# A change to a kernel

A Trainium2 kernel in Tile. Each change is traced through the code before it is run; then its result is given, and at the end why.

## The inputs

From the reference program:

~~~python
D_MODEL = 1024
BATCH = 1
SEQ = 512
DEPTH = 2
CHUNK = 64
D_RWKV = D_MODEL // 2
HEAD_SIZE = 64
N_HEADS = D_RWKV // HEAD_SIZE
D_DECAY_LORA = max(32, int(round(1.8 * D_MODEL ** 0.5 / 32)) * 32)
D_AAA_LORA = max(32, int(round(1.8 * D_MODEL ** 0.5 / 32)) * 32)
D_MV_LORA = max(32, int(round(0.7 * D_MODEL ** 0.5 / 32)) * 32)
D_GATE_LORA = max(32, int(round(0.6 * D_MODEL ** 0.8 / 32)) * 32)
D_POOL = D_MODEL // 2
POOL_WINDOWS = (2, 4, 8, 16)
N_POOL_GROUPS = len(POOL_WINDOWS)
POOL_GROUP = D_POOL // N_POOL_GROUPS
D_FF = ((8 * D_MODEL // 3 + 255) // 256) * 256
N_SHIFT = 3 * D_RWKV + D_DECAY_LORA + D_AAA_LORA + D_GATE_LORA
N_IN = N_SHIFT + D_POOL + 2 * D_MODEL
N_MOD = 6 * D_MODEL
EPS_RMS = 1e-6
EPS_GN = 64e-5
kernel_name = "hybrid_rwkv7_multipool_adaln_trunk"
_drawn_inputs = setup_inputs
def setup_inputs(seed: int = 0) -> dict:
    key = jax.random.key(seed)
    ks = iter(jax.random.split(key, 32))
    f32 = jnp.float32
    def nrm(shape, s):
        return jax.random.normal(next(ks), shape, f32) * s
    def uni(shape, lo, hi):
        return jax.random.uniform(next(ks), shape, f32, lo, hi)
    L, Lv = DEPTH, DEPTH - 1
    return {
        "x": nrm((BATCH, SEQ, D_MODEL), 1.0),
        "c": nrm((BATCH, D_MODEL), 1.0),
        "ada_w": nrm((L, D_MODEL, N_MOD), 0.5 * D_MODEL ** -0.5),
        "ada_b": nrm((L, N_MOD), 0.1),
        "norm1_g": 1.0 + nrm((L, D_MODEL), 0.1),
        "w_in": nrm((L, D_MODEL, N_IN), D_MODEL ** -0.5),
        "v_down": nrm((Lv, D_MODEL, D_MV_LORA), D_MODEL ** -0.5),
        "mu_shift": uni((L, N_SHIFT), 0.0, 1.0),
        "mu_v": uni((Lv, D_MV_LORA), 0.0, 1.0),
        "w0": uni((L, D_RWKV), -6.0, -1.0),
        "w_up": nrm((L, D_DECAY_LORA, D_RWKV), 0.5 * D_DECAY_LORA ** -0.5),
        "a0": nrm((L, D_RWKV), 0.1),
        "a_up": nrm((L, D_AAA_LORA, D_RWKV), 0.5 * D_AAA_LORA ** -0.5),
        "v0": nrm((Lv, D_RWKV), 0.1),
        "v_up": nrm((Lv, D_MV_LORA, D_RWKV), 0.5 * D_MV_LORA ** -0.5),
        "g_up": nrm((L, D_GATE_LORA, D_RWKV), D_GATE_LORA ** -0.5),
        "k_k": 0.85 + nrm((L, D_RWKV), 0.05),
        "k_a": 1.0 + nrm((L, D_RWKV), 0.05),
        "r_k": nrm((L, N_HEADS, HEAD_SIZE), 0.1),
        "lnx_g": 1.0 + nrm((L, D_RWKV), 0.1),
        "lnx_b": nrm((L, D_RWKV), 0.02),
        "pool_w": nrm((L, N_POOL_GROUPS, POOL_GROUP, POOL_GROUP), POOL_GROUP ** -0.5),
        "pool_scale": 1.0 + nrm((L, D_POOL), 0.1),
        "proj_a": nrm((L, D_RWKV, D_MODEL), D_RWKV ** -0.5),
        "proj_b": nrm((L, D_POOL, D_MODEL), D_POOL ** -0.5),
        "w_out": nrm((L, D_MODEL, D_MODEL), D_MODEL ** -0.5),
        "norm2_g": 1.0 + nrm((L, D_MODEL), 0.1),
        "w_gu": nrm((L, D_MODEL, 2 * D_FF), D_MODEL ** -0.5),
        "w_down": nrm((L, D_FF, D_MODEL), D_FF ** -0.5),
        "final_g": 1.0 + nrm((D_MODEL,), 0.1),
    }
def setup_inputs(seed=0):
    import zlib
    import numpy as np
    out = dict(_drawn_inputs(seed))
    spreads = {}
    factors = {'v_down': 2.925,
     'mu_v': 6.544,
     'w_up': 8.0,
     'a0': 8.0,
     'v0': 8.0,
     'v_up': 2.981,
     'k_k': 5.308,
     'k_a': 5.143,
     'lnx_g': 4.264,
     'lnx_b': 8.0}
    for name, (base, spread) in spreads.items():
        noise = np.random.default_rng([zlib.crc32(name.encode()), seed]).standard_normal(out[name].shape)
        drawn = base * np.exp(spread * noise) if base else spread * noise
        out[name] = __import__('jax').numpy.asarray(drawn.astype(out[name].dtype))
    for name, factor in factors.items():
        out[name] = (out[name] * factor).astype(out[name].dtype)
    return out
~~~

## The kernel

This version passes the check below. Parts that the changes do not touch are left out, as marked.

~~~python
import itertools
import math
from contextlib import ExitStack
import numpy as np
import concourse.bacc as bacc
import concourse.bass as bass
import concourse.tile as tile
from concourse import mybir
from concourse.bass_utils import run_bass_kernel_spmd
F32 = mybir.dt.float32
F32R = mybir.dt.float32r
AF = mybir.ActivationFunctionType
ALU = mybir.AluOpType
PSUM = bass.MemoryType.PSUM
DRAM = bass.MemoryType.DRAM
P = 128
D = 1024
S = 512
L = 2
KC = D // P
FF = 2816
FC = FF // P
NJ = 4
C = 64
NC_ = S // C
N_SHIFT = 1824
N_POOL = 512
WINDOWS = (2, 4, 8, 16)
PAD = 16
DECAY = math.exp(-0.5)
EPS_RMS = 1e-6
EPS_GN = 64e-5
O_R, O_K, O_V, O_WL, O_GL = 0, 512, 1024, 1536, 1664
LORA, GL, GV, POOL0, KRV0, GATE0 = 0, 1, 2, 3, 7, 19
N_CH = 35
COLS = {}
def _layout():
    at = 0
    for l in range(L):
        for name, n in (
            ("ada_b", 48), ("norm1_g", 8), ("mu", 15), ("w0", 4), ("a0", 4), ("v0", 4),
            ("k_k", 4), ("k_a", 4), ("r_k", 4), ("lnx_g", 4), ("lnx_b", 4),
            ("pool_scale", 4), ("norm2_g", 8),
        ):
            COLS[name, l] = at
            at += n
    COLS["final_g"] = at
    return at + 8
N_COLS = _layout()
PARS = [(0, slice(0, C), slice(C, P)), (1, slice(C, P), slice(0, C))]
SOME = (1, 1)
NORM = (16, 4)
EARLY = (3, 6, 6, 6)
FIRST = 3
SLOT = (
    ((8, True, 1), (8, True, 1), (8, True, 1)),
    (
        (0, False, 0), (3, True, 0), (3, False, 1), (2, False, 0), (4, True, 1), (3, False, 0), (3, False, 1),
        (4, True, 0), (1, False, 0), (1, False, 0),
    ),
)
SOLVE = (51, 2)
CHAIN = (1, 2, 1, 1)
ALL = slice(0, S)
HALVES = (slice(0, S // 2), slice(S // 2, S))
CST = {"ident": (0, 128), "block": (128, 128), "mask": (256, 128), "reset": (384, 512), "count": (896, 64)}
N_CST = 960
def constants():
    cst = np.zeros((P, N_CST), np.float32)
    p = np.arange(P)
    cst[:, 0:128] = np.eye(P)
    cst[:, 128:256] = (p[:, None] // C) == (p[None, :] // C)
    s, t = (p % C)[:, None], np.arange(C)[None, :]
    cst[:, 256:320] = s < t
    cst[:, 320:384] = s <= t
    cst[:, 384:896] = (np.arange(S) % C != 0)[None, :]
    for g, w in enumerate(WINDOWS):
        cst[:, 896 + 16 * g : 912 + 16 * g] = (1.0 / np.minimum(np.arange(1, 17), w))[None, :]
    return cst
class Trunk:
    def __init__(self, ctx, tc, a, out):
        self.ctx, self.tc, self.nc, self.a, self.out = ctx, tc, tc.nc, a, out
        self.pinned, self.last, self.by_dma = False, None, False
        self.third, self.turn, self.ahead = None, 0, 1
        nc = self.nc
        pool = lambda **k: ctx.enter_context(self.pool(**k))
        self.const = pool(name="const", bufs=1)
        self.wraw = pool(name="wraw", bufs=3)
        self.whl = pool(name="whl", bufs=2)
# ... lines 90 to 92 left out
        self.cst = self.const.tile([P, N_CST], F32, name="cst")
        self.cols = self.const.tile([P, N_COLS], F32, name="cols")
        self.ones = self.const.tile([P, P], F32, name="ones")
        self.mean = self.const.tile([P, 1], F32, name="mean")
        self.eps = self.const.tile([P, 2], F32, name="eps")
        self.mods = [self.const.tile([P, 48], F32, name=f"mods{l}") for l in range(L)]
        self.gsc = [self.const.tile([P, 16], F32, name=f"gsc{l}") for l in range(L)]
        self.omm = [self.const.tile([P, 15], F32, name=f"omm{l}") for l in range(L)]
        self.omka = [self.const.tile([P, 4], F32, name=f"omka{l}") for l in range(L)]
        self.xs = [self.dram.tile([P, S], F32, name=f"xs{k}") for k in range(KC)]
        self.vf = [self.dram.tile([P, S], F32, name=f"vf{j}") for j in range(NJ)]
    def pool(self, **k):
        if "space" in k:
            return self.tc.tile_pool(**k)
        return self.tc.tile_pool(reuse_waits="tile", **k)
    def c(self, name):
        at, n = CST[name]
        return self.cst[:, at : at + n]
    def col(self, key, i, rows=slice(0, P)):
        at = COLS[key] + i
        return self.cols[rows, at : at + 1]
    def acc(self):
        return self.psum.tile([P, S], F32, tag="acc", name="acc")
    def m(self):
        return self.psum.tile([P, S], F32, tag="m", name="m")
    def weights(self, src, engine=None, pool=None):
        nc = self.nc
        raw = self.wraw.tile([P, 1024], F32, tag="raw", name="raw")
        nc.sync.dma_start(raw, src)
        if pool is None:
            pool = self.whl
            if self.third is not None:
                self.turn = (self.turn + 1) % 3
                pool = self.whl if self.turn else self.third
        hi = pool.tile([P, 1024], F32R, tag="whi", name="whi")
        lo = pool.tile([P, 1024], F32R, tag="wlo", name="wlo")
        nc.scalar.copy(hi, raw)
        if self.by_dma:
            nc.scalar.activation(lo, raw, AF.Copy, scale=-1.0)
            nc.gpsimd.dma_start(lo, src, accum_op=ALU.add)
        else:
            nc.vector.tensor_tensor(lo, raw, hi.bitcast(F32), ALU.subtract)
        return hi, lo
    def weights_in(self, l, i, engine=None, pool=None):
        if i != GV:
            return self.weights(self.a["w_in"][l, i], engine, pool)
        nc = self.nc
        raw = self.wraw.tile([P, 1024], F32, tag="raw", name="raw")
        nc.sync.dma_start(raw, self.a["w_in"][l, i])
        both = (pool or self.whl).tile([P, 1024], F32R, tag="whi", name="whi")
        cut = lambda t, at: t.rearrange("p (k n) -> p k n", n=P)[:, :, at : at + C]
        nc.scalar.copy(cut(both, 0), cut(raw, 0))
        (engine or nc.vector).tensor_tensor(cut(both, C), cut(raw, C), cut(both, 0).bitcast(F32), ALU.subtract)
        return both, None
    def mm(self, *args, transpose=False, **k):
        tensor = self.nc.tensor
        i = (tensor.transpose if transpose else tensor.matmul)(*args, **k).ins
        if self.pinned and self.last:
            order = mybir.DependencyInfo(mybir.DependencyClass.NoSync, mybir.DependencyReason.DATA)
            self.tc.add_manual_dep(i, self.last.name, order, reason="order")
        self.last = i
    def block(self, ps, w, i, hi, lo, start, stop):
        if w[1] is None:
            passes = [(ps, P, hi), (ps[0:C], C, lo)]
            for n, (o, m, x) in enumerate(passes if start else passes[::-1]):
                self.mm(o, w[0][:, i * P : i * P + m], x, start=start and n == 0, stop=stop and n == 1)
            return
        wh, wl = w[0][:, i * P : (i + 1) * P], w[1][:, i * P : (i + 1) * P]
        self.mm(ps, wh, hi, start=start, stop=False)
        self.mm(ps, wh, lo, start=False, stop=False)
        self.mm(ps, wl, hi, start=False, stop=stop)
    def split(self, hi, lo, x, engine=None):
        nc = self.nc
        nc.scalar.copy(hi, x)
        (engine or nc.vector).tensor_tensor(lo, x, hi.bitcast(F32), ALU.subtract)
    def rows(self, l, i, pool=None):
        raw = (pool or self.wraw).tile([P, 1024], F32, tag="raw", name="raw")
        self.nc.sync.dma_start(raw, self.a["ada"][l, i])
        return raw
    def modulation(self, l, which, raws=None):
        nc = self.nc
        b = COLS["ada_b", l]
        for i in which:
            raw = raws[i] if raws else self.rows(l, i)
            nc.vector.tensor_tensor_reduce(
                out=raw, in0=raw, in1=self.cact, scale=1.0, scalar=self.cols[:, b + i : b + i + 1],
                op0=ALU.mult, op1=ALU.add, accum_out=self.mods[l][:, i : i + 1],
            )
    def some(self, n):
        for _ in range(n):
            if self.todo:
                l, i = self.todo.pop(0)
                self.modulation(l, [i])
    def gains(self, l, which, lo=0, hi=KC):
        nc = self.nc
        g = COLS[("norm1_g", "norm2_g")[which], l]
        at = 24 * which + 8
        nc.vector.scalar_tensor_tensor(
            out=self.gsc[l][:, 8 * which + lo : 8 * which + hi], in0=self.mods[l][:, at + lo : at + hi],
            scalar=1.0, in1=self.cols[:, g + lo : g + hi], op0=ALU.add, op1=ALU.mult,
        )
    def start(self):
        nc, a = self.nc, self.a
        self.cact = self.const.tile([P, D], F32, name="cact")
        nc.sync.dma_start(self.cact, a["c"].partition_broadcast(P))
        nc.sync.dma_start(self.cols, a["cols"])
        nc.sync.dma_start(self.cst, a["cst"])
        nc.gpsimd.memset(self.ones, 1.0)
        nc.gpsimd.memset(self.mean, 1.0 / D)
        nc.gpsimd.memset(self.eps[:, 0:1], EPS_RMS)
        nc.gpsimd.memset(self.eps[:, 1:2], EPS_GN)
        nc.scalar.activation(self.cact, self.cact, AF.Silu)
        self.sqrt_soon()
        for l in range(L):
            k = COLS["k_a", l]
            m = COLS["mu", l]
            nc.gpsimd.tensor_scalar(
                self.omm[l], self.cols[:, m : m + 15], -1.0, 1.0, ALU.mult, ALU.add
            )
            nc.gpsimd.tensor_scalar(
                self.omka[l], self.cols[:, k : k + 4], -1.0, 1.0, ALU.mult, ALU.add
            )
    def sqrt_soon(self):
        t = self.const.tile([P, 2], F32, tag="soon", name="soon")
        self.tc.keep_in_program_order(self.nc.scalar.activation(t, self.eps, AF.Sqrt))
    def square(self, x, k, hs):
        nc = self.nc
        if k == 0:
            self.ssum = self.tmp.tile([P, S], F32, tag="ssum", name="ssum", bufs=1)
            nc.scalar.activation(self.ssum[:, hs], x[:, hs], AF.Square)
        else:
            sq = self.tmp.tile([P, S], F32, tag="sq", name="sq", bufs=2)
            nc.scalar.activation(sq[:, hs], x[:, hs], AF.Square)
            nc.vector.tensor_tensor(self.ssum[:, hs], self.ssum[:, hs], sq[:, hs], ALU.add)
    def rstd(self, hs, between=lambda: None):
        nc = self.nc
        n = (hs.stop - hs.start) // P
        st = self.m()
        for w in range(n):
            at = hs.start + w * P
            self.mm(st[:, w : w + 1], self.ssum[:, at : at + P], self.mean, start=True, stop=True)
        r = self.tmp.tile([P, 4], F32, tag="r4", name="r4", bufs=2)
        nc.scalar.activation(r[:, 0:n], st[:, 0:n], AF.Sqrt, bias=self.eps[:, 0:1])
        nc.vector.reciprocal(r[:, 0:n], r[:, 0:n])
        dg = self.tmp.tile([P, S], F32, tag="sq", name="dg", bufs=2)
        for w in range(n):
            nc.vector.tensor_scalar(
                dg[:, w * P : (w + 1) * P], self.c("ident"), r[:, w : w + 1], None, ALU.mult
            )
        between()
        rb = st[:, 0 : n * P]
        self.mm(rb, self.ones, dg[:, 0 : n * P], start=True, stop=True)
        return rb
    def new_h(self):
        self.h = [
            (
                self.hp.tile([P, S], F32R, tag=f"hh{k}", name="hh"),
                self.hp.tile([P, S], F32R, tag=f"hl{k}", name="hl"),
            )
            for k in range(KC)
        ]
    def modulated(self, l, which, x, rb, k, hs):
        nc = self.nc
        n = hs.stop - hs.start
        t = self.tmp.tile([P, S], F32, tag="nt", name="nt", bufs=2)[:, 0:n]
        nc.vector.tensor_tensor(t, x[:, hs], rb, ALU.mult)
        h = self.tmp.tile([P, S], F32, tag="nh", name="nh", bufs=2)[:, 0:n]
        sh = self.mods[l][:, 24 * which + k : 24 * which + k + 1]
        g = self.gsc[l][:, 8 * which + k : 8 * which + k + 1]
        self.behind = nc.vector.tensor_scalar(h, t, g, sh, ALU.mult, ALU.add)
        hi, lo = self.h[k]
        nc.scalar.copy(hi[:, hs], h)
        (nc.gpsimd if k % 2 else nc.vector).tensor_tensor(lo[:, hs], h, hi[:, hs].bitcast(F32), ALU.subtract)
    def residual(self, m, ps, l, which, x, hs):
        nc = self.nc
        at = 16 + 24 * which + m
        nc.vector.scalar_tensor_tensor(
            out=x[:, hs], in0=ps[:, hs], scalar=self.mods[l][:, at : at + 1], in1=x[:, hs],
            op0=ALU.mult, op1=ALU.add,
        )
        self.square(x, m, hs)
    def stream(self, items, bank=None):
        ws = []
        for i, (_, done) in enumerate(items):
            while len(ws) < min(len(items), i + 1 + self.ahead):
                ws.append(self.weights(*items[len(ws)][0]))
            ps = (bank or self.acc)()
            for k in range(KC):
                self.block(ps, ws[i], k, *self.h[k], k == 0, k == KC - 1)
                if k == KC - 1:
                    done(ps)
                yield
    def go(self, stream, n=None):
        while n is None or n > 0:
            if next(stream, self) is self:
                return
            n = n and n - 1
    def outer(self, banks, ws, hs):
        for k in range(KC):
            hi, lo = self.h[k]
            for ps, w in zip(banks, ws):
                self.block(ps[:, hs], w, k, hi[:, hs], lo[:, hs], k == 0, k == KC - 1)
                yield
    def banked(self, ws):
        return [self.acc() if i < 4 else self.m() for i in range(len(ws))]
    def onward(self, l, which, xs, soon, late, last):
        self.new_h()
        a, b = HALVES
        self.go(last(a))
        ws, banks = soon(), None
        self.pinned = True
        under = last(b)
        for hs in HALVES:
            self.go(under, NORM[0])
            rb = self.rstd(hs, lambda: self.go(under, NORM[1]))
            for k in range(KC):
                self.modulated(l, which, xs[k], rb, k, hs)
            self.go(under)
            if banks is None:
                ws += late()
                banks = self.banked(ws)
            under = self.outer(banks, ws, hs)
        self.go(under)
        self.pinned = False
        return banks
    def shifted(self, l, ps, mu, dst):
        nc = self.nc
        if mu == GV:
            z = self.pt("z")[0:C]
            dst = dst[0:C]
            nc.scalar.copy(z, ps[C:])
            nc.vector.tensor_tensor(z, z, ps[0:C], ALU.add)
            n, x = C, z
        else:
            n, x = P, ps
        nc.scalar.activation(dst, x, AF.Copy, scale=self.omm[l][0:n, mu : mu + 1])
        nc.vector.scalar_tensor_tensor(
            out=dst[:, 1:], in0=x[:, 0 : S - 1], scalar=self.col(("mu", l), mu, slice(0, n)), in1=dst[:, 1:],
            op0=ALU.mult, op1=ALU.add,
        )
    def loras(self, l, sm, sl):
        nc = self.nc
        sub = lambda out, x, hi: nc.vector.tensor_tensor(out, x, hi.bitcast(F32), ALU.subtract)
        raw = [self.wraw.tile([P, 1024], F32, tag="raw", name="raw") for _ in range(3)]
        nc.sync.dma_start(raw[0], self.a["wa_up"][l])
        nc.sync.dma_start(raw[1][0:96, :], self.a["gv_up"][l])
        nc.sync.dma_start(raw[2][:, 0:512], self.a["g_up"][l])
        self.wa = [sl.tile([P, n], F32R, name=f"wa{n}") for n in (1024, 512)]
        nc.scalar.copy(self.wa[0], raw[0])
# ... lines 342 to 344 left out
        self.wgv = [p.tile([96, 512], F32R, name="wgv") for p in (sm, sl)[: l + 1]]
# ... lines 346 to 349 left out
        self.wg = [sm.tile([P, 512], F32R, name=f"wg{i}") for i in range(2)]
        self.split(*self.wg, raw[2][:, 0:512])
        self.xwa = [sl.tile([P, S], F32R, name=f"xwa{i}") for i in range(2)]
        self.xgv = [p.tile([96, S], F32R, name="xgv") for p in (sm, sl)[: l + 1]]
        self.xg = [sm.tile([P, S], F32R, name=f"xg{i}") for i in range(2)]
# ... lines 355 to 372 left out
    def gate(self, j, pool):
        nc = self.nc
        js = slice(j * P, (j + 1) * P)
        ps = self.m()
        self.mm(ps, self.wgv[0][:, js], self.xgv[0], start=True, stop=False)
        for w, x in ((0, 0), (0, 1), (1, 0)):
            self.mm(ps, self.wg[w][:, js], self.xg[x], start=False, stop=(w == 1))
        g = pool.tile([P, S], F32, tag="o", name="g", bufs=2)
        nc.scalar.copy(g, ps)
        nc.sync.dma_start(self.g[:, j, :], g)
    def up(self, i, js):
        nc = self.nc
        ps = self.m()
        h = PARS[i][1]
        self.mm(
            ps, self.wa[0][:, 512 * i + js.start : 512 * i + js.stop], self.xwa[i], start=True, stop=False
        )
        self.mm(ps, self.wa[1][h, js], self.xwa[i][h], start=False, stop=True)
        return ps
    def pt(self, name):
        return self.pre.tile([P, S], F32, tag="p", name=name)
    def pooled(self, l, zs, st, fill):
        nc, tc = self.nc, self.tc
        with self.pool(name="pl", bufs=1, side="right") as pl:
            pw = pl.tile([P, 512], F32, name="pw")
            nc.sync.dma_start(pw, self.a["pool_w"][l])
            yb = []
            for g in range(4):
                ps = zs[g]
                self.some(SOME[0])
                z = pl.tile([P, PAD + S], F32, tag="z", name="z", bufs=2)
                nc.gpsimd.memset(z[:, 0:PAD], 0.0)
                nc.scalar.copy(z[:, PAD:], ps)
                s, n = z, 1
                for i in range(g + 1):
                    q = pl.tile([P, PAD + S], F32, tag="q", name="q", bufs=2)
                    o = 2 * n - 1
                    eng = nc.gpsimd if i % 2 == 0 else nc.vector
                    eng.tensor_tensor(q[:, o:], s[:, o:], s[:, o - n : PAD + S - n], ALU.add)
                    s, n = q, 2 * n
                pd = pl.tile([P, S], F32, tag="pd", name="pd", bufs=2)
# ... lines 414 to 416 left out
                hd = pl.tile([P, 16], F32, tag="hd", name="hd", bufs=2)
# ... lines 418 to 420 left out
                nc.vector.tensor_tensor(pd[:, 0:16], hd, z[:, PAD : PAD + 16], ALU.subtract)
                self.go(st, KC)
                self.go(fill, EARLY[g])
                self.gate(g, pl)
                py = self.m()
                self.mm(py, pw[:, g * P : (g + 1) * P], pd, start=True, stop=True)
                sc = self.col(("pool_scale", l), g)
                hi = pl.tile([P, S], F32R, tag=f"yh{g}", name="yh")
                lo = pl.tile([P, S], F32R, tag=f"yl{g}", name="yl")
# ... lines 430 to 432 left out
                )
                yb.append((hi, lo))
            self.pb = []
            for m in range(KC):
                if m % 2 == 0:
                    w = self.weights(self.a["proj_b"][l, m // 2])
                ps = self.acc()
                for k in range(4):
                    self.block(ps, w, 4 * (m % 2) + k, *yb[k], k == 0, k == 3)
                o = pl.tile([P, S], F32, tag="o", name="o", bufs=2)
                nc.scalar.copy(o, ps)
                d = self.dram.tile([P, S], F32, tag=f"pb{m}", name="pb")
                nc.sync.dma_start(d, o)
                self.pb.append(d)
                self.some(SOME[1])
    def sums(self, x):
        ps = self.m()
        self.mm(ps, self.c("block"), x, start=True, stop=True)
        return ps
    def front(self, l, j):
# ... lines 453 to 481 left out
        pp = pre.tile([P, NC_, C + 1], F32, tag="p", name="pp")
        nc.gpsimd.memset(pp[:, :, 0:1], 1.0)
        nc.scalar.activation(pp[:, :, 1:], lc.rearrange("p (c t) -> p c t", t=C), AF.Exp, scale=-DECAY)
        pi = lc
        nc.scalar.activation(pi, lc, AF.Exp, scale=DECAY)
        nc.gpsimd.tensor_copy(self.pc[:, j, :], pp[:, :, C])
        yield
        nc.vector.scalar_tensor_tensor(
            out=kk, in0=k, scalar=self.col(("k_k", l), j), in1=kk, op0=ALU.mult, op1=ALU.mult
        )
        nc.vector.tensor_tensor(k, k, t, ALU.mult)
        nc.gpsimd.tensor_tensor(a, a, kk, ALU.mult)
        ct = lambda x: x.rearrange("p (c t) -> p c t", t=C)
        kr = self.kr[:, j, :, :]
        nc.gpsimd.tensor_tensor(kr[:, :, 0:C], ct(kk), pp[:, :, 0:C], ALU.mult)
        nc.gpsimd.tensor_tensor(kr[:, :, C:P], ct(r), pp[:, :, 1:], ALU.mult)
        rk = t
        nc.vector.scalar_tensor_tensor(
            out=rk, in0=r, scalar=self.col(("r_k", l), j), in1=k, op0=ALU.mult, op1=ALU.mult
        )
        bk = pre.tile([P, NC_, 2, C], F32, tag="bk", name="bk", bufs=2)
# ... lines 503 to 508 left out
    def back(self, l, j):
# ... lines 510 to 512 left out
        if l == 0:
            nc.sync.dma_start(self.vf[j], v)
        else:
            d = self.pt("d")
            nc.sync.dma_start(d, self.vf[j])
            nc.gpsimd.tensor_tensor(d, d, v, ALU.subtract)
            nc.vector.tensor_tensor(d, d, sv, ALU.mult)
            nc.vector.tensor_tensor(v, v, d, ALU.add)
        bv = rk
        nc.vector.tensor_tensor(bv, ps, v, ALU.mult)
        nc.gpsimd.tensor_scalar(bv, bv, self.col(("lnx_b", l), j), None, ALU.add)
        for par, h, o in PARS:
            nc.sync.dma_start(self.bv[PARS[j % 2][1], 2 * (j // 2) + par, :], bv[h])
        yield
        mask = self.c("mask").unsqueeze(1).to_broadcast([P, 4, P])
# ... lines 528 to 565 left out
    def solve(self):
        nc, tc = self.nc, self.tc
        B = 32
        units = [(j, c) for j in range(NJ) for c in range(NC_)]
        with self.pool(name="sv", bufs=1, side="right") as sv:
            tmp = sv.tile([P, B, B], F32, name="tmp")
            A = sv.tile([P, B, B], F32, name="A")
            T = sv.tile([P, B, B], F32, name="T")
            tn = sv.tile([P, B, B], F32, name="tn")
            y1 = A
            nc.gpsimd.memset(T, 0.0)
            nc.gpsimd.memset(T.rearrange("p a b -> p (a b)")[:, 0 : B * B : B + 1], 1.0)
            quads = [
                (q // 2, slice(q * B, (q + 1) * B), slice((q % 2) * B, (q % 2 + 1) * B)) for q in range(4)
            ]
            for par, rows, t in quads:
                if t.start:
                    nc.gpsimd.memset(self.tt[rows, :, 0:B], 0.0)
                nc.vector.transpose(
                    A[rows].rearrange("p t (j c) -> p t j c", j=NJ),
# ... lines 586 to 606 left out
            below = [(slice(q * C, q * C + B), slice(q * C + B, (q + 1) * C)) for q in range(2)]
            us = lambda g: slice(16 * g, 16 * g + 16)
            for g in range(2):
                ps = self.m()
# ... lines 611 to 638 left out
    def chain(self, l, sc):
        nc = self.nc
        units = [(j, par, h, o) for j in range(NJ) for par, h, o in PARS]
        js = lambda j: slice(j * C, (j + 1) * C)
        heads = lambda ps: ps[:, 0 : NJ * C].rearrange("p (j t) -> p j t", t=C)
        hk = past = None
        read = iter(())
        for c in range(NC_):
# ... lines 647 to 653 left out
            zs = sc.tile([P, NJ * C], F32, tag="zs", name="zs", bufs=1)
# ... lines 655 to 666 left out
            if c < NC_ - 1:
# ... lines 668 to 672 left out
                hn = sc.tile([P, NJ, C], F32, tag="hn", name="hn", bufs=2)
# ... lines 674 to 678 left out
                for par, h, o in PARS:
                    nc.vector.tensor_tensor(
                        self.vt[h, :, c + 1, par, :], hn[h], pc[h].to_broadcast([C, NJ, C]), ALU.mult
                    )
                nc.gpsimd.tensor_tensor(hn, hn, pc.to_broadcast([P, NJ, C]), ALU.mult)
            if c % 2 == 0:
                y2 = self.acc().rearrange("p (c n) -> p c n", c=2)
            y = y2[:, c % 2, :]
            if c:
                for j, par, h, o in units:
                    self.mm(y[h, js(j)], self.kr[h, j, c, C:P], hk[h, j, :], start=(j == 0), stop=False)
            for j, par, h, o in units:
                self.mm(
# ... lines 692 to 703 left out
    def read(self, l, sc, c, y):
        nc = self.nc
        ts = slice(c * C, (c + 2) * C)
        b = sc.tile([P, NJ, 2 * C], F32, tag="b", name="b", bufs=2)
        nc.sync.dma_start(b, self.bv[:, :, ts])
        g = sc.tile([P, NJ, 2 * C], F32, tag="g", name="g", bufs=2)
        nc.sync.dma_start(g, self.g[:, :, ts])
        n = 2 * NJ
        st = sc.tile([P, n, 6], F32, tag="st", name="st", bufs=2)
        mv = sc.tile([P, n, 2], F32, tag="mv", name="mv", bufs=2)
# ... lines 714 to 721 left out
        yn = sc.tile([P, n, C], F32, tag="yn", name="yn", bufs=1)
        yield
        yt = self.acc().rearrange("p (j t) -> p j t", t=2 * C)
        for k in range(2):
            for i in range(NJ * k, NJ * k + NJ):
                nc.vector.tensor_scalar(
                    yn[:, i, :], y8[:, i, :], mv[:, i, 0:1], mv[:, i, 1:2], ALU.subtract, ALU.mult
                )
            yield
        for k in range(2):
            for i in range(2):
                at = NJ * k + 2 * i
                self.mm(
                    yt[:, 2 * i : 2 * i + 2, k * C : (k + 1) * C],
                    yn[:, at : at + 2, :].rearrange("p j t -> p (j t)"), self.c("ident"), transpose=True,
                )
        for j in range(NJ):
            nc.vector.scalar_tensor_tensor(
                out=b[:, j, :], in0=yt[:, j, :], scalar=self.col(("lnx_g", l), j), in1=b[:, j, :],
                op0=ALU.mult, op1=ALU.add,
            )
        nc.gpsimd.tensor_tensor(b, b, g, ALU.mult)
        hi, lo = self.ya[0][:, :, ts], self.ya[1][:, :, ts]
        nc.scalar.copy(hi, b)
        nc.vector.tensor_tensor(lo, b, hi.bitcast(F32), ALU.subtract)
    def mixer(self, l):
        nc, tc = self.nc, self.tc
        right = ExitStack()
        low = ExitStack()
        deep = ExitStack()
        self.third = deep.enter_context(self.pool(name="third", bufs=1, side="right"))
        self.pre = right.enter_context(self.pool(name="pre", bufs=13, side="right"))
        sl = right.enter_context(self.pool(name="sl", bufs=1, side="right"))
        sm = low.enter_context(self.pool(name="sm", bufs=1, side="right"))
        zs = [self.early.pop(g) for g in range(POOL0, KRV0) if g in self.early]
        rest = range(POOL0 + len(zs), KRV0)
        st = self.stream([((self.a["w_in"][l, g],), zs.append) for g in rest], self.m)
        self.go(st, KC)
        self.g = self.dram.tile([P, NJ, S], F32, tag="g", name="gd")
        self.krv = {}
        def krv(j, i):
            def done(ps):
                if i == 0:
                    self.krv[j] = []
                t = self.pt("krv"[i])
                self.shifted(l, ps, 3 + 3 * j + i, t)
                self.krv[j].append(t)
            return (self.a["w_in"][l, KRV0 + 3 * j + i],), done
        fill = self.stream([krv(j, i) for j in range(NJ) for i in range(3)])
        self.go(fill, FIRST)
        self.loras(l, sm, sl)
        self.pooled(l, zs, st, fill)
        st = fill
        self.ahead, self.by_dma = 2, True
        low.close()
        gate = {}
        with ExitStack() as ctx:
            fresh = self.pt
            def gated(i, m):
                def done(ps):
                    g = fresh("g")
                    nc.scalar.activation(g, ps, AF.Sigmoid)
                    d = self.dram.tile([P, S], F32, tag=f"g{i}{m}", name="gd")
                    nc.sync.dma_start(d, g)
                    gate[i, m] = d
                return (self.a["w_in"][l, GATE0 + 8 * i + m], nc.gpsimd), done
            gates = self.stream([gated(i, m) for i in range(2) for m in range(KC)])
            rw = ctx.enter_context(self.pool(name="rw", bufs=1))
            self.kr = rw.tile([P, NJ, NC_, P], F32, name="kr")
            self.ar = rw.tile([P, NJ, 2, NC_, P], F32, name="ar")
            self.bt = rw.tile([P, NJ, 2, NC_, C], F32, name="bt")
            self.vt = rw.tile([P, NJ, NC_, 2, C], F32, name="vt")
            self.pc = rw.tile([P, NJ, NC_], F32, name="pc")
            self.bv = self.dram.tile([P, NJ, S], F32, tag="bv", name="bvd")
            self.half = {}
            for j in range(NJ + 1):
                steps = [(self.front(l, j) if j < NJ else iter(()), True), (self.back(l, j - 1) if j else iter(()), False)]
                steps = {ahead: g for g, ahead in steps}
                fill = st if j < NJ - 1 else gates
                for n, ahead, some in SLOT[min(j, 1)]:
                    next(steps[ahead], None)
                    self.go(fill, n if j < NJ - 1 else (n + 1) // 2)
                    if some:
                        self.some(1)
            right.close()
            gp = ctx.enter_context(self.pool(name="gp", bufs=1))
            fresh = lambda name: gp.tile([P, S], F32, tag=name, name=name, bufs=2)
            self.tt = gp.tile([P, NJ * NC_, C], F32, name="tt")
            solve = self.solve()
            next(solve)
            self.go(gates, SOLVE[0])
            self.pinned = True
            for _ in solve:
                self.go(gates, SOLVE[1])
            yap = right.enter_context(self.pool(name="ya", bufs=1, side="right"))
            self.ya = [yap.tile([P, NJ, S], F32R, name=n) for n in ("yah", "yal")]
            with self.pool(name="ch", bufs=1) as sc:
                for step in self.chain(l, sc):
                    self.go(gates, CHAIN[step])
            self.pinned = False
            proj = [self.weights(self.a["proj_a"][l, 0])]
            self.go(gates)
        ya = [(self.ya[0][:, j, :], self.ya[1][:, j, :]) for j in range(NJ)]
        self.xp = self.left.enter_context(self.pool(name="xp", bufs=1))
        self.tmp = self.left.enter_context(self.pool(name="t2", bufs=1))
        self.some(len(self.todo) - 8)
        if l == 0:
            self.gains(l, 1)
        with ExitStack() as ctx:
            mx = ctx.enter_context(self.pool(name="mx", bufs=1))
            mixed = []
            with self.pool(name="mg", bufs=3) as mg:
                for m in range(KC):
                    while len(proj) < min(4, m // 2 + 3):
                        proj.append(self.weights(self.a["proj_a"][l, len(proj)]))
                    w = proj[m // 2]
                    ps = self.acc()
                    for k in range(4):
                        self.block(ps, w, 4 * (m % 2) + k, *ya[k], k == 0, k == 3)
                    g0, g1, pb = (mg.tile([P, S], F32, tag=n, name=n) for n in ("g0", "g1", "pb"))
                    nc.sync.dma_start(g0, gate[0, m])
                    nc.sync.dma_start(g1, gate[1, m])
                    nc.sync.dma_start(pb, self.pb[m])
                    nc.gpsimd.tensor_tensor(g1, g1, pb, ALU.mult)
                    nc.vector.tensor_tensor(g0, ps, g0, ALU.mult)
                    nc.vector.tensor_tensor(g0, g0, g1, ALU.add)
                    hi = mx.tile([P, S], F32R, name=f"mh{m}")
                    lo = mx.tile([P, S], F32R, name=f"ml{m}")
                    self.split(hi, lo, g0)
                    mixed.append((hi, lo))
            right.close()
            deep.close()
            self.sqrt_soon()
            self.by_dma, self.third, self.ahead = False, None, 1
            wo = ctx.enter_context(self.pool(name="wo", bufs=3))
            wk = ctx.enter_context(self.pool(name="wk", bufs=4))
            def product(m, w, hs):
                ps = self.acc() if hs.start == 0 else self.m()
                for k in range(KC):
                    hi, lo = mixed[k]
                    self.block(ps[:, hs], w, k, hi[:, hs], lo[:, hs], k == 0, k == KC - 1)
                    if k == KC - 1:
                        self.residual(m, ps, l, 0, self.x[m], hs)
                    yield
            for m in range(KC):
                x = self.xp.tile([P, S], F32, tag=f"x{m}", name="x")
                nc.sync.dma_start(x, self.a["x"][m] if l == 0 else self.xs[m])
                self.x.append(x)
            wout = lambda m, pool=None: self.weights(self.a["w_out"][l, m], None, pool)
            for m in range(5):
                self.go(product(m, wout(m), ALL))
            w = [wout(m, wo) for m in range(5, KC)]
            self.banks = self.onward(
                l, 1, self.x,
                lambda: [self.weights(self.a["w_gu"][l, i], nc.gpsimd if i % 2 else None, wk) for i in range(4)],
                lambda: [],
                lambda hs: itertools.chain(*(product(5 + i, w[i], hs) for i in range(3))),
            )
    def mlp(self, l):
        nc, tc = self.nc, self.tc
        right, left = ExitStack(), ExitStack()
        mr = right.enter_context(self.pool(name="mr", bufs=1, side="right"))
        ml = left.enter_context(self.pool(name="ml", bufs=1))
        hid = []
        for m in range(FC):
            ps = []
            for i in range(2 * m, 2 * m + 2):
                if i < len(self.banks):
                    ps.append(self.banks[i])
                else:
                    w = self.weights(self.a["w_gu"][l, i], nc.gpsimd if i % 2 == 1 else None)
                    ps.append(self.acc())
                    for k in range(KC):
                        self.block(ps[-1], w, k, *self.h[k], k == 0, k == KC - 1)
                    with tc.issue_after(self.behind.ins):
                        self.some(1)
            s = mr.tile([P, S], F32, tag="s", name="s", bufs=2)
            nc.scalar.activation(s, ps[0], AF.Silu)
            nc.vector.tensor_tensor(s, s, ps[1], ALU.mult)
            pool = ml if m < 8 else mr
            hi = pool.tile([P, S], F32R, name=f"fh{m}")
            lo = pool.tile([P, S], F32R, name=f"fl{m}")
            self.split(hi, lo, s)
            hid.append((hi, lo))
        self.sqrt_soon()
        if l < L - 1:
            self.gains(l + 1, 0)
        t3 = right.enter_context(self.pool(name="t3", bufs=1, side="right"))
        ws = {}
        def product(m, hs):
            ps = self.acc() if hs.start == 0 else self.m()
            for k in range(FC):
                n = m * FC + k
                if n // 8 not in ws:
                    ws[n // 8] = self.weights(
                        self.a["w_down"][l, n // 8], None, t3 if n // 8 == FC - 1 else None
                    )
                hi, lo = hid[k]
                self.block(ps[:, hs], ws[n // 8], n % 8, hi[:, hs], lo[:, hs], k == 0, k == FC - 1)
                if k == FC - 1:
                    self.residual(m, ps, l, 1, self.x[m], hs)
                    if l < L - 1:
                        nc.sync.dma_start(self.xs[m][:, hs], self.x[m][:, hs])
                yield
        for m in range(KC - 1):
            self.go(product(m, ALL))
            self.some(3)
        if l < L - 1:
            self.gains(l + 1, 1)
            def weights(i, pool=None):
                return self.weights_in(l + 1, i, nc.gpsimd if i % 2 else None, pool)
            def late():
                right.close()
                left.close()
                wk = self.left.enter_context(self.pool(name="wk", bufs=2))
                return [weights(i, wk) for i in range(2, 4)]
            banks = self.onward(l + 1, 0, self.x, lambda: [weights(i) for i in range(2)], late, lambda hs: product(KC - 1, hs))
            self.early = dict(enumerate(banks))
        else:
            self.go(product(KC - 1, HALVES[0]))
            under = product(KC - 1, HALVES[1])
            self.pinned = True
            for hs in HALVES:
                self.go(under, NORM[0])
                rb = self.rstd(hs, lambda: self.go(under, NORM[1]))
                for k in range(KC):
                    at = COLS["final_g"] + k
                    x = self.x[k][:, hs]
                    nc.vector.scalar_tensor_tensor(
                        out=x, in0=x, scalar=self.cols[:, at : at + 1], in1=rb, op0=ALU.mult, op1=ALU.mult
                    )
                    nc.sync.dma_start(self.out[k][:, hs], x)
                self.go(under)
            right.close()
            left.close()
    def run(self):
        nc, tc = self.nc, self.tc
        with self.pool(name="t1", bufs=1) as self.tmp, self.pool(name="w0", bufs=7) as w0:
            xin = []
            for k in range(KC):
                x = w0.tile([P, S], F32, name=f"xi{k}", bufs=1)
                nc.sync.dma_start(x, self.a["x"][k])
                xin.append(x)
            self.start()
            for k in range(KC):
                self.square(xin[k], k, ALL)
            ws, raws = [], {}
            for k in range(KC):
                raws[KC + k] = self.rows(0, KC + k, w0)
                raws[k] = self.rows(0, k, w0)
                if k < KRV0:
                    ws.append(self.weights_in(0, k, nc.gpsimd, w0))
            self.new_h()
            rb = self.rstd(ALL)
            for k in range(KC):
                self.modulation(0, (KC + k, k), raws)
                self.gains(0, 0, k, k + 1)
                self.modulated(0, 0, xin[k], rb, k, ALL)
            banks = self.banked(ws)
            self.go(self.outer(banks, ws, ALL))
            self.early = dict(enumerate(banks))
        self.todo = [(0, i) for i in range(16, 48)]
        for l in range(L):
            self.x = []
            with ExitStack() as self.left:
                self.mixer(l)
                if l < L - 1:
                    self.todo += [(l + 1, i) for i in range(48)]
                self.mlp(l)
def lay_out(i):
# ... lines 992 to 997 left out
    def blocks(w, kc):
        l, k, n = w.shape
        w = w.reshape(l, kc, P, n // P, P).transpose(0, 3, 2, 1, 4)
        return w
# ... lines 1002 to 1007 left out
    for g in range(4):
        idx.append((POOL0 + g, np.arange(N_SHIFT + g * P, N_SHIFT + (g + 1) * P)))
    for j in range(NJ):
        for n, o in enumerate((O_K, O_R, O_V)):
            idx.append((KRV0 + 3 * j + n, np.arange(o + j * P, o + (j + 1) * P)))
    for g in range(16):
        at = N_SHIFT + N_POOL + g * P
        idx.append((GATE0 + g, np.arange(at, at + P)))
    for ch, cols in idx:
        win[:, :, ch * P : ch * P + len(cols)] = i["w_in"][:, :, cols]
        if cols[0] < N_SHIFT:
            m = ch if ch < POOL0 else ch - KRV0 + 3
            mu[:, m, : len(cols)] = i["mu_shift"][:, cols]
    win[1:, :, GV * P + 32 : GV * P + 64] = i["v_down"]
    mu[1:, GV, 32:64] = i["mu_v"]
    win[:, :, GV * P + C : (GV + 1) * P] = win[:, :, GV * P : GV * P + C]
    a["w_in"] = con(blocks(win, KC).reshape(L, N_CH, P, D))
    for n in ("proj_a", "proj_b"):
        a[n] = con(
            blocks(i[n][:, swap] if n == "proj_a" else i[n], 4).reshape(L, 4, 2, P, 4, P).transpose(0, 1, 3, 2, 4, 5).reshape(L, 4, P, D)
        )
    a["w_out"] = con(blocks(i["w_out"], KC).reshape(L, KC, P, D))
    gu = i["w_gu"].reshape(L, D, 2, FC, P).transpose(0, 1, 3, 2, 4).reshape(L, D, 2 * FF)
    a["w_gu"] = con(blocks(gu, KC).reshape(L, 2 * FC, P, D))
# ... lines 1032 to 1043 left out
    def put(key, v):
        v = v.reshape(-1, P).T
        cols[:, COLS[key] : COLS[key] + v.shape[1]] = v
# ... lines 1047 to 1055 left out
def build(nc, arrays):
    aps = {
        n: nc.dram_tensor(f"in_{n}", v.shape, F32, kind="ExternalInput").ap() for n, v in arrays.items()
    }
    out = nc.dram_tensor("out_y", (KC, P, S), F32, kind="ExternalOutput").ap()
    with tile.TileContext(nc) as tc, ExitStack() as ctx:
        Trunk(ctx, tc, aps, out).run()
def kernel(**inputs):
    nc = bacc.Bacc("TRN2", target_bir_lowering=False, num_devices=1)
    arrays = lay_out(inputs)
    build(nc, arrays)
    r = run_bass_kernel_spmd(nc, [{f"in_{n}": v for n, v in arrays.items()}], core_ids=[0])
    y = r.results[0]["out_y"]
    return np.ascontiguousarray(y.reshape(D, S).T).reshape(1, S, D)
~~~

## The check

Each version is built for the chip and then run in the instruction-level simulator with its race detector on. The run must end, and the outputs must be finite and agree with the reference within bounds. A version can fail by a data race, a semaphore race, a deadlock, NaN or inf, wrong values, a read of memory that it has not written, or a refusal by the build. The simulator fills memory that was never written with NaN and refuses most reads of bytes that still belong to an earlier tile. Tile gives a tile its slot at its first write; tiles of one tag take their slots in the order in which the code first writes them, while other ready work may be reordered; a deadlock over slots is found when the kernel is built. The race detector takes semaphore waits and drains, with what follows from them, as order. Queue order serves between TensorE's matmuls and transposes, except in the row-tile case below; on another engine it does not order a compute instruction's write after an earlier compute instruction's read, whatever the distance. It also counts as data races, when nothing orders them, two engines on one PSUM bank and 32-partition quadrant, reads included; two matmuls from different row tiles of one tiling mode into one bank and quadrant; and two Pool instructions in which different Q7 cores both read or both write the same 16 partitions, the cores being counted from each operand's start partition. A wait on an engine's compute instruction covers its earlier compute instructions. Most reads of SBUF or PSUM bytes last written under another tensor's name are refused, padding included.

## Change 1, to the kernel above

~~~diff
--- before.py
+++ after.py
@@ -60,7 +60,7 @@
     ),
 )
 SOLVE = (51, 2)
-CHAIN = (1, 2, 1, 1)
+CHAIN = (1, 2, 0, 2)
 ALL = slice(0, S)
 HALVES = (slice(0, S // 2), slice(S // 2, S))
 CST = {"ident": (0, 128), "block": (128, 128), "mask": (256, 128), "reset": (384, 512), "count": (896, 64)}
@@ -305,12 +305,12 @@
         for hs in HALVES:
             self.go(under, NORM[0])
             rb = self.rstd(hs, lambda: self.go(under, NORM[1]))
-            for k in range(KC):
-                self.modulated(l, which, xs[k], rb, k, hs)
             self.go(under)
             if banks is None:
                 ws += late()
                 banks = self.banked(ws)
+            for k in range(KC):
+                self.modulated(l, which, xs[k], rb, k, hs)
             under = self.outer(banks, ws, hs)
         self.go(under)
         self.pinned = False
@@ -740,7 +740,7 @@
                 out=b[:, j, :], in0=yt[:, j, :], scalar=self.col(("lnx_g", l), j), in1=b[:, j, :],
                 op0=ALU.mult, op1=ALU.add,
             )
-        nc.gpsimd.tensor_tensor(b, b, g, ALU.mult)
+        nc.vector.tensor_tensor(b, b, g, ALU.mult)
         hi, lo = self.ya[0][:, :, ts], self.ya[1][:, :, ts]
         nc.scalar.copy(hi, b)
         nc.vector.tensor_tensor(lo, b, hi.bitcast(F32), ALU.subtract)
@@ -829,11 +829,14 @@
             self.gains(l, 1)
         with ExitStack() as ctx:
             mx = ctx.enter_context(self.pool(name="mx", bufs=1))
-            mixed = []
+            mixed, outs = [], []
+            wout = lambda m, pool=None: self.weights(self.a["w_out"][l, m], None, pool)
             with self.pool(name="mg", bufs=3) as mg:
                 for m in range(KC):
                     while len(proj) < min(4, m // 2 + 3):
                         proj.append(self.weights(self.a["proj_a"][l, len(proj)]))
+                    if m in (5, 7):
+                        outs.append(wout(len(outs)))
                     w = proj[m // 2]
                     ps = self.acc()
                     for k in range(4):
@@ -850,9 +853,7 @@
                     self.split(hi, lo, g0)
                     mixed.append((hi, lo))
             right.close()
-            deep.close()
             self.sqrt_soon()
-            self.by_dma, self.third, self.ahead = False, None, 1
             wo = ctx.enter_context(self.pool(name="wo", bufs=3))
             wk = ctx.enter_context(self.pool(name="wk", bufs=4))
             def product(m, w, hs):
@@ -867,9 +868,11 @@
                 x = self.xp.tile([P, S], F32, tag=f"x{m}", name="x")
                 nc.sync.dma_start(x, self.a["x"][m] if l == 0 else self.xs[m])
                 self.x.append(x)
-            wout = lambda m, pool=None: self.weights(self.a["w_out"][l, m], None, pool)
             for m in range(5):
-                self.go(product(m, wout(m), ALL))
+                while len(outs) < min(5, m + 3):
+                    outs.append(wout(len(outs)))
+                self.go(product(m, outs[m], ALL))
+            self.by_dma, self.third, self.ahead = False, None, 1
             w = [wout(m, wo) for m in range(5, KC)]
             self.banks = self.onward(
                 l, 1, self.x,
@@ -877,6 +880,7 @@
                 lambda: [],
                 lambda hs: itertools.chain(*(product(5 + i, w[i], hs) for i in range(3))),
             )
+        deep.close()
     def mlp(self, l):
         nc, tc = self.nc, self.tc
         right, left = ExitStack(), ExitStack()
@@ -941,17 +945,19 @@
             self.go(product(KC - 1, HALVES[0]))
             under = product(KC - 1, HALVES[1])
             self.pinned = True
+            rbs = []
             for hs in HALVES:
                 self.go(under, NORM[0])
-                rb = self.rstd(hs, lambda: self.go(under, NORM[1]))
+                rbs.append(self.rstd(hs, lambda: self.go(under, NORM[1])))
+                self.go(under)
+            for hs, rb in zip(HALVES, rbs):
                 for k in range(KC):
                     at = COLS["final_g"] + k
                     x = self.x[k][:, hs]
                     nc.vector.scalar_tensor_tensor(
                         out=x, in0=x, scalar=self.cols[:, at : at + 1], in1=rb, op0=ALU.mult, op1=ALU.mult
                     )
-                    nc.sync.dma_start(self.out[k][:, hs], x)
-                self.go(under)
+                    (nc.scalar if k % 2 else nc.sync).dma_start(self.out[k][:, hs], x)
             right.close()
             left.close()
     def run(self):
~~~

### Trace

1. The hunks, in order.
- a. `CHAIN` becomes (1, 2, 0, 2): gate matmul steps issued between chain steps.
- b. `onward`: `go(under)`, `late()` and `banked` move ahead of `modulated`; PSUM tags "acc" and "m", tile `st`/`rb`.
- c. `read`: `b * g` moves from GpSimd to VectorE.
- d. `mixer`: `wout(0)` and `wout(1)` are loaded at m = 5 and 7 of the proj loop; pools `whl` (bufs 2), `third` (bufs 1).
- e. `deep.close()` and the reset of `by_dma, third, ahead` leave their place; `third` stays open beside `wo`, `wk`.
- f. The `w_out` loop prefetches up to two weights ahead through the rotation.
- g. `deep.close()` ends `mixer`.
- h. Last `mlp`: both `rstd` run first, then the scaling; odd stores go to the ScalarE queue.

2. Hunk a. `go(stream, n)` loops `while n is None or n > 0`, so n = 0 issues nothing. The sum of the tuple's entries stays 5, and `self.go(gates)` afterwards drains the rest. The yield points of `chain` are left out. Only interleaving moves.

3. Hunk c. `b` and `g` are SBUF fp32 tiles starting at partition 0, legal for VectorE. Its neighbours are the `scalar_tensor_tensor` writes of `b` and the final subtract, all on the tracked tile `b`, so the waits are generated.

4. Hunk d, slot count. `turn = (turn + 1) % 3` and `pool = self.whl if self.turn else self.third` give the cycle whl, whl, third. A weight therefore takes the slot of the weight three before it, whatever the phase. Loads: m = 0 brings proj1 and proj2, m = 2 brings proj3, which replaces proj0 (read at m = 0, 1). `outs[0]` at m = 5 replaces proj1, read at m = 2, 3. `outs[1]` at m = 7 replaces proj2, read at m = 4, 5. Each reader is written before the load and needs nothing from it, so there is no cycle.

5. Hunk f. At m = 0 the list grows to min(5, 3) = 3: `outs[2]` replaces proj3 (m = 6, 7, done). At m = 1 it grows to 4: `outs[3]` replaces `outs[0]`, read by product 0, already written. At m = 2 `outs[4]` replaces `outs[1]`. At m = 3 and 4 nothing loads. Three weights live in three slots.

6. `by_dma` stays True for these five. `lo` is written as `-raw` by ScalarE, then `nc.gpsimd.dma_start(lo, src, accum_op=ALU.add)` adds. The Trainium skill, "DMA: Bandwidth & Descriptors", puts accumulate and cast on the GpSimd queue, which is the queue used. The DMA reads `lo` after a ScalarE write under the same name, and `src` is `w_out[l, m]`, a [128, 1024] block like the others. The flag is reset before `wout(m, wo)`.

7. Hunk b, PSUM in the `mixer` call. The definition of `self.psum` (lines 90 to 92) is left out. `run` holds 4 "acc" and 3 "m" banks live at once (7 weights), and PSUM has 8 banks, so "acc" has at least 4 slots and "m" 3 or 4. Here the four banks are all "acc". For half a the "m" order becomes product5(b), `st`, product6(b), product7(b). `st` is held until `modulated` reads `rb`. With three slots product7(b) reuses product5's bank, freed by `residual`. In the VectorE stream that residual precedes `modulated`, so it is not blocked.

8. Is `ssum` disturbed? `square` allocates a new `ssum` only at k == 0, and these products run m = 5 to 7. `rstd(b)` still follows the whole of `under`(b) in program order. For half b, `under` is `outer(a)`, written after `modulated(a)` at the end of the previous trip, so `h` is written before it is read.

9. The `mlp` call for l = 0: `late()` still runs after `go(under)` has finished `product(7, b)`, so `hid` and `t3` are read before their pools close. The four banks are "acc", and "m" holds product(b) and `st` only. `modulated` uses `tmp` and `hp`, neither closed by `late()`.

10. Hunk h. At half a, `go(under)` finishes product(7, b), including its `residual` and `square`. `rstd(b)` follows, and both `st` tiles stay live: at most three "m" tiles. The scaling of `x[:, a]` comes after all squares. A plain fp32 store from ScalarE is a hardware-descriptor DMA to disjoint `out[k][:, hs]`. This closes.

11. Hunks e and g, pool order. `third` opens first on the right side; `right` closes above it; nothing else on that side is open at `deep.close()`, and `mlp` opens `mr` afterwards. Order holds. The growth is 2 × 4 KiB = 8 KiB per partition while `wo` and `wk` are open.

12. SBUF total at that point, per partition, in bytes:
- const: cst 3840, cols 4 × 238 = 952, ones 512, cact 4096, mods 384, gsc 128, omm 120, omka 32, mean, eps, soon 20: 10084 before padding
- wraw 3 × 4096 = 12288
- whl 2 × 8192 = 16384
- hp 16 × 2048 = 32768, if its unseen definition has one buffer
- xp 8 × 2048 = 16384
- t2: ssum 2048, sq 4096, nt 4096, nh 4096, r4 32: 14368
- mx 16 × 2048 = 32768
- wo 3 × 8192 = 24576
- wk 4 × 8192 = 32768

The sum is 192388 in the passing code, and 200580 with `third`.

13. The Trainium skill, "SBUF", gives about 208 KiB usable on trn2. The margin is about 12,200 bytes, about 12 KiB. Padding on roughly twenty small tiles costs well under 1 KiB. Could closed pools still count? `mg` (3 tags × 3 × 2048 = 18432) closes before `wo` opens, and `ya` (16384) is closed by `right.close()`. The proj phase with `mg`, `ya` and `third` is unchanged. Only an unprinted pool above 12 KiB would overflow; `psum`, `hp` and `dram` account for the three omitted lines.

14. Can `banked` before `modulated` deadlock? Slots are taken at first write, in `outer`, after `modulated`. In `mixer` the "acc" tiles of products 5 to 7 (half a) are released by residuals written earlier. With `pinned` set the TensorE order is: `st` matmuls, four steps, `rb`, rest of `under`, `outer`. None of these waits on a VectorE instruction that needs a later matmul.

15. `self.behind` is still set in the last `modulated` call; `issue_after` in `mlp` uses it as before.

16. Weighing. No step reaches a fault. The riskiest new access is the three-deep `w_out` prefetch through `whl`/`third`, closed by `min(5, m + 3)` against three slots. Next is SBUF space with `third` held open, closed by the 12 KiB margin. The remaining doubt is the PSUM interleaving under the new `CHAIN`, whose lines are left out. The version is expected to pass.

Verdict before the run: it passes the check (chance of passing: 74 in 100).

### Result

The version deadlocked.

~~~text
DeadlockException: Deadlock detected!
Tile whi_7323 (needed by I-7325, InstTensorCopy from kernel.py::129) is waiting for a slot of tag 'whi' (without tag= or offset=, a tile's tag is its name) of pool 'third' (bufs=1); all of that tag's slots are held by whi_7165.
Tile raw_7529 (needed by I-7530, InstDMACopy from kernel.py::121) is waiting for a slot of tag 'raw' (without tag= or offset=, a tile's tag is its name) of pool 'wraw' (bufs=3); all of that tag's slots are held by raw_7321, raw_7438, raw_7483.
Tile whi_7485 (needed by I-7487, InstTensorCopy from kernel.py::129) is waiting for a slot of tag 'whi' (without tag= or offset=, a tile's tag is its name) of pool 'whl' (bufs=2); all of that tag's slots are held by whi_7363, whi_7433.
Tile wlo_7486 (needed by I-7488, InstActivation from kernel.py::131) is waiting for a slot of tag 'wlo' (without tag= or offset=, a tile's tag is its name) of pool 'whl' (bufs=2); all of that tag's slots are held by wlo_7364, wlo_7434.
If the tiles on a line above must be live at the same time, raise bufs= for their tag or give some of them another tag.
  line 1072, in kernel: build(nc, arrays)
  line 1067, in build: with tile.TileContext(nc) as tc, ExitStack() as ctx:
~~~

## Trying a fix

The deadlock is in layer 1. The first line of the message names pool `third`: `whi_7323`, the third `proj_b` weight, waits for `whi_7165`, the fourth krv weight. `fill` loads that weight in `pooled` (`FIRST` + `EARLY` = 24 steps, `ahead` = 1) and reads it only after all four `proj_b` weights. On the other lines, raw and `whl` tiles queue behind it. `turn` survives between layers: layer 0 made 12 + 4 + 16 + 4 = 36 rotated loads, and the retained `third` adds five `w_out` loads. Layer 1 therefore starts at 2, and its ninth load lands on 0, in `third`; formerly its seventh mixer-order position gave 7 % 3 = 1, in `whl`. Recounted: that krv load is seventh, so (2 + 7) % 3 = 0. A repair must restore the starting phase; resetting `turn` where `third` opens keeps the prefetch.

~~~diff
--- before.py
+++ after.py
@@ -751,4 +751,5 @@
         deep = ExitStack()
         self.third = deep.enter_context(self.pool(name="third", bufs=1, side="right"))
+        self.turn = 0
         self.pre = right.enter_context(self.pool(name="pre", bufs=13, side="right"))
         sl = right.enter_context(self.pool(name="sl", bufs=1, side="right"))
~~~

Layer 1 starts at 0 again, so the fourth krv weight is in `whl`. The `proj_b` loads take `whl`, `third`, `whl`, `whl` and use the other `whl` slot while it stays live. Layer 0 is unchanged, and no space is added. In both layers the five `w_out` loads start at the same phase, where earlier readers are already written. A later fault in the final `mlp` or a race that the deadlock hid remains possible, but the printed order shows none. Chance of passing: 86 in 100.

The patched version passed the check.

The run confirms that restoring the phase removes the deadlock; it does not test any hunk alone, and the patched version was not run on a chip. The patch cures the fault and gives up no part of the change. The placement still depends on the count of loads before `pooled`. Resetting `turn` at the end of `mixer` would serve too. "its ninth load lands on 0" is false: the load that lands on 0 in `third` here is layer 1's seventh, as the recount (2 + 7) % 3 = 0 says. "A repair must restore the starting phase" is too strict: any placement that keeps the fourth krv weight out of `third` removes this wait. The counts assume that no left-out line calls `weights`; the message and the passing run agree with them.

## Why change 1 failed

The check's rule decides the case: tiles of one tag are first written in code order. Item 3's matmuls write an "acc" tile that comes after those of the `proj_b` loop, so its slot cannot be freed before that loop's loads, and the wait is truly circular. Before the change, `turn` = 1 put item 3 in `whl`, whose second slot stayed in use; that protected these lines.

On a chip. The build stops while the instructions are being ordered, so no program exists and nothing reaches a chip.

The trace in hindsight. Step 4 went wrong: "A weight therefore takes the slot of the weight three before it, whatever the phase." That is forced only for `third`; `whl` has two slots, so a long-held weight there leaves the other in use. The phase was assumed not to matter. No step followed `self.turn`, set to 0 only in `__init__`, into layer 1. Counting layer 0's `weights` calls that are made without a pool while `self.third` is set, and then running `fill` through `pooled`, would have shown it. Step 16 inherited the error.

Step 7's order is false: `NORM[0]` = 16 finishes product5(b) and product6(b) before `st`; its conclusion survives. Step 13's naming of the three omitted lines is a guess. The patched version keeps hunks a, b, c and h as well as the prefetch.

To carry over. When a change adds or removes calls that advance a counter choosing between pools, carry the counter into the next layer. Check there that no prefetched tile with late readers lands in the one-slot pool ahead of a load into that same pool that its readers must follow.
